# A change to a kernel

A Trainium2 kernel in raw Bass. Each change is traced through the code before it is run; then its result is given, and at the end why.

## The inputs

From the reference program:

~~~python
D_MODEL = 1024
BATCH = 1
SEQ = 128
DEPTH = 2
DEC_BATCH = 1
DEC_SEQ = 1024
PAST_LEN = 128
GRID_W = 64
N_MIXERS = 2
N_DIFF_LAYERS = (DEPTH + 1) // 2
N_GQA_LAYERS = DEPTH // 2
DIFF_HEADS = 8
DIFF_HEAD_DIM = 64
DIFF_WIDTH = DIFF_HEADS * 2 * DIFF_HEAD_DIM
GQA_HEADS = 16
GQA_KV_HEADS = 4
GQA_GROUP = GQA_HEADS // GQA_KV_HEADS
GQA_HEAD_DIM = 64
GQA_Q_WIDTH = GQA_HEADS * GQA_HEAD_DIM
GQA_KV_WIDTH = GQA_KV_HEADS * GQA_HEAD_DIM
ROPE_DIM = 64
ROPE_THETA = 10000.0
D_FF = 2816
CONV_WIDTH = 3
Q_BLOCK = 128
NORM_EPS = 1e-6
N_MOD = 6
kernel_name = "hybrid_diffattn_gqa_convffn_dit_step"
_drawn_inputs = setup_inputs
def setup_inputs(seed: int = 0) -> dict:
    key = jax.random.key(seed)
    ks = jax.random.split(key, 25)
    nrm = lambda k, shape: jax.random.normal(k, shape, jnp.float32)
    dh2 = 2 * DIFF_HEAD_DIM
    return {
        "x_prompt": nrm(ks[0], (BATCH, SEQ, D_MODEL)),
        "x_sample": nrm(ks[1], (DEC_BATCH, DEC_SEQ, D_MODEL)),
        "cache_k_diff": nrm(ks[2], (DEC_BATCH, N_DIFF_LAYERS, DIFF_HEADS, PAST_LEN, dh2)),
        "cache_v_diff": nrm(ks[3], (DEC_BATCH, N_DIFF_LAYERS, DIFF_HEADS, PAST_LEN, dh2)),
        "cache_k_gqa": nrm(ks[4], (DEC_BATCH, N_GQA_LAYERS, GQA_KV_HEADS, PAST_LEN, GQA_HEAD_DIM)),
        "cache_v_gqa": nrm(ks[5], (DEC_BATCH, N_GQA_LAYERS, GQA_KV_HEADS, PAST_LEN, GQA_HEAD_DIM)),
        "c": nrm(ks[6], (DEC_BATCH, D_MODEL)),
        "c_ctx": nrm(ks[7], (D_MODEL,)),
        "mod_w": nrm(ks[8], (DEPTH, D_MODEL, N_MOD * D_MODEL)) * D_MODEL ** -0.5,
        "mod_b": nrm(ks[9], (DEPTH, N_MOD * D_MODEL)) * 0.02,
        "norm_attn": 1.0 + 0.05 * nrm(ks[10], (DEPTH, D_MODEL)),
        "norm_ffn": 1.0 + 0.05 * nrm(ks[11], (DEPTH, D_MODEL)),
        "w_qkv_diff": nrm(ks[12], (N_DIFF_LAYERS, D_MODEL, 3 * DIFF_WIDTH)) * D_MODEL ** -0.5,
        "w_o_diff": nrm(ks[13], (N_DIFF_LAYERS, DIFF_WIDTH, D_MODEL)) * DIFF_WIDTH ** -0.5,
        "lambda_diff": 0.1 * nrm(ks[14], (N_DIFF_LAYERS, 4, DIFF_HEAD_DIM)),
        "subln_diff": 1.0 + 0.05 * nrm(ks[15], (N_DIFF_LAYERS, dh2)),
        "w_qkv_gqa": nrm(ks[16], (N_GQA_LAYERS, D_MODEL, GQA_Q_WIDTH + 2 * GQA_KV_WIDTH)) * D_MODEL ** -0.5,
        "w_o_gqa": nrm(ks[17], (N_GQA_LAYERS, GQA_Q_WIDTH, D_MODEL)) * GQA_Q_WIDTH ** -0.5,
        "q_norm_gqa": 1.0 + 0.05 * nrm(ks[18], (N_GQA_LAYERS, GQA_HEAD_DIM)),
        "k_norm_gqa": 1.0 + 0.05 * nrm(ks[19], (N_GQA_LAYERS, GQA_HEAD_DIM)),
        "w_up": nrm(ks[20], (DEPTH, D_MODEL, 2 * D_FF)) * D_MODEL ** -0.5,
        "conv_w": nrm(ks[21], (DEPTH, CONV_WIDTH, 2 * D_FF)) * CONV_WIDTH ** -0.5,
        "conv_b": nrm(ks[22], (DEPTH, 2 * D_FF)) * 0.02,
        "w_down": nrm(ks[23], (DEPTH, D_FF, D_MODEL)) * D_FF ** -0.5,
        "final_norm": 1.0 + 0.05 * nrm(ks[24], (D_MODEL,)),
    }
def setup_inputs(seed=0):
    import zlib
    import numpy as np
    out = dict(_drawn_inputs(seed))
    spreads = {}
    factors = {'cache_k_gqa': 5.487, 'cache_v_gqa': 5.064, 'q_norm_gqa': 8.0, 'conv_b': 3.801}
    for name, (base, spread) in spreads.items():
        noise = np.random.default_rng([zlib.crc32(name.encode()), seed]).standard_normal(out[name].shape)
        drawn = base * np.exp(spread * noise) if base else spread * noise
        out[name] = __import__('jax').numpy.asarray(drawn.astype(out[name].dtype))
    for name, factor in factors.items():
        out[name] = (out[name] * factor).astype(out[name].dtype)
    return out
~~~

## The kernel

This version passes the check below. Parts that the changes do not touch are left out, as marked.

~~~python
from collections import namedtuple
from contextlib import ExitStack
import numpy as np
import concourse.bass as bass
from concourse import mybir
F32 = mybir.dt.float32
F32R = mybir.dt.float32r
ALU = mybir.AluOpType
ACT = mybir.ActivationFunctionType
AX = mybir.AxisListType
P = 128
D = 1024
KC = D // P
NS = 1024
NP = 128
T = NS + NP
TT = T // P
NB = 384
NN = T // NB
# ... lines 20 to 22 left out
HEADS = 8
DH = 64
# ... lines 25 to 45 left out
class Ring:
# ... lines 47 to 49 left out
        self.before, self.per_head, self.head = before, per_head, head
        self.index = 0 if head is None else head
    def bank(self, name):
        return WORK + (self.before + self.names[name]) % 2
    def earlier(self, name):
        return self.index * (self.per_head // 2) + (self.before + self.names[name]) // 2
    def done(self, name):
        return self.index * self.per_head + self.before + self.names[name] + 1
# ... lines 58 to 61 left out
    def wait_read(self, eng, free, name):
        eng.wait_ge(*self.read(free, name))
    def read(self, free, name):
        return free[self.bank(name)], self.earlier(name) + 1
# ... lines 66 to 83 left out
def build(nc, a):
# ... lines 85 to 87 left out
    with ctx:
# ... lines 89 to 92 left out
        g.ones_v = sb("ones_v", [P, 1])
        g.ones_h = sb("ones_h", [P, 2])
        g.half = sb("half", [P, 16])
        g.par = sb("par", [P, 5 * P])
        g.mod = sb("mod", [P, 2 * NMOD, 2])
        g.sc = sb("sc", [P, KC, 32])
        g.coef = sb("coef", [P, 4, KC, 2])
# ... lines 100 to 105 stand in the diff
        g.wl = sb("wl", [P, 2, KC, P], F32R)
        g.one = sb("one", [P, 1])
        g.oh_save = nc.dram_tensor("oh_save", [HEADS, P, T], F32, kind="Internal").ap()
        g.ol_save = nc.dram_tensor("ol_save", [HEADS, P, T], F32, kind="Internal").ap()
        with ExitStack() as s:
            g.x = s.enter_context(nc.sbuf_tensor("x_a", [P, KC, T], F32))
            phase_input(g)
        for layer in range(2):
            with ExitStack() as s:
                (phase_diff_attention, phase_gqa_attention)[layer](g)
            with ExitStack() as s:
                g.x = s.enter_context(nc.sbuf_tensor(f"x_{layer}", [P, KC, T], F32))
# ... lines 118 to 142 left out
    pe.matmul(out, w_lo, m_hi, start=False, stop=False)
    return pe.matmul(out, w_hi, m_lo, start=False, stop=stop)
def linear_bank(g, pe, bank, wh, wl, n):
    for k in range(KC):
        last = product(pe, g.PS[:, bank, 0:NB], wh[:, k, :], wl[:, k, :], g.Hh[:, k, n * NB:(n + 1) * NB],
# ... lines 148 to 150 left out
def load_out_weights(g, eng, layer, m, sem):
# ... lines 152 to 154 left out
    rows = g.a.w_o_gqa[0].rearrange("(p u i d) n -> u d p i n", p=2, u=2, i=4)
    for u in range(2):
        for p in range(2):
            eng.dma_start(g.wr[u * DH:(u + 1) * DH, m % 2, 4 * p:4 * p + 4, :],
                          rows[u, :, p, :, m * P:(m + 1) * P]).then_inc(sem, 16)
def first_out_weights(g, sp, b, layer):
    load_out_weights(g, sp, layer, 0, b.wo_in0)
    load_out_weights(g, sp, layer, 1, b.wo_in1)
def first_out_weights_hi(g, act, b, layer, m):
    act.wait_ge((b.wo_in0, b.wo_in1)[m], 16 * OUT_DMAS[layer])
    act.activation(g.wh[:, m, :, :], g.wr[:, m, :, :], ACT.Copy).then_inc(b.wo_hi, 1)
def first_out_weights_lo(g, pool, b, m):
    pool.wait_ge(b.wo_hi, m + 1)
    pool.tensor_tensor(g.wl[:, m, :, :], g.wr[:, m, :, :], g.wh[:, m, :, :].bitcast(F32), ALU.subtract).then_inc(b.wo_lo, 1)
OUT_LOADS = 16 * 2 * (HEADS - 1)
def load_outputs(g, sp, b):
    for k in range(HEADS - 1):
        sp.dma_start(g.Hh[:, k, :].bitcast(F32), g.oh_save[k]).then_inc(b.o_in, 16)
        sp.dma_start(g.Hl[:, k, :].bitcast(F32), g.ol_save[k]).then_inc(b.o_in, 16)
def store_output(g, pool, b, h, p, last, y, start):
    t0, n = PAIRS[p]
# ... lines 176 to 180 left out
    else:
        hi, lo = b.yh[:, 0:n * P], b.yl[:, 0:n * P]
        pool.wait_ge(b.y_out, 16 * pieces + 16)
    pool.tensor_tensor(hi, y, g.one[:, :].to_broadcast([P, n * P]), ALU.mult).then_inc(b.y_split, 1)
    pool.wait_ge(b.y_split, pieces + start + 1)
    pool.tensor_tensor(lo, y, hi.bitcast(F32), ALU.subtract).then_inc(b.y_split, 1)
    if not last:
        pool.wait_ge(b.y_split, pieces + start + 2)
        for save, part in ((g.oh_save, hi), (g.ol_save, lo)):
            pool.dma_start(save[bass.ds(h, 1), :, cols].rearrange("o p t -> (o p) t"), part.bitcast(F32)).then_inc(b.y_out, 16)
# ... lines 191 to 204 left out
    def __init__(self, g, b, index, which, order, stat_banks, full=None):
        self.g, self.b, self.index, self.which, self.order = g, b, index, which, order
# ... lines 207 to 213 left out
        self.full = full
# ... lines 215 to 230 left out
        done = sums_before(self.order, e)
# ... lines 232 to 303 left out
def phase_input(g):
# ... lines 305 to 317 left out
    with stack, nc.Block() as block:
        @block.sync
        def _(sp):
# ... lines 321 to 339 left out
            sp.dma_start(b.lrow[:, :, :].rearrange("p a d -> p (a d)"),
                         a.lambda_diff.rearrange("l a d -> (l a d)").partition_broadcast(P)).then_inc(b.lam_in, 16)
# ... lines 342 to 352 left out
        def _(act):
# ... lines 354 to 366 left out
            for j in range(2):
                act.wait_ge(w_in[j], 16)
                act.activation(g.wh[:, j, :, :], g.wr[:, j, :, :], ACT.Copy).then_inc(b.w_hi, 1)
# ... lines 370 to 372 left out
            act.activation(b.mrow[:, :], PS[:, 2, :], ACT.Copy).then_inc(b.mod_row, 1)
# ... lines 374 to 377 left out
        def _(pool):
            pool.memset(b.rows[:, :, :], 0.0).then_inc(b.zeroed, 1)
# ... lines 380 to 392 left out
            pool.memset(g.ones_h[0:DH, 0:1], 1.0 / DH).then_inc(b.const, 1)
            pool.wait_ge(b.const, 9)
            pool.memset(g.ones_h[DH:P, 1:2], 1.0 / DH).then_inc(b.const, 1)
# ... lines 396 to 451 left out
        def _(dve):
# ... lines 453 to 466 left out
            def guard(n):
                dve.wait_ge(b.x_sq, 3 * n + 3)
                dve.tensor_scalar(b.ms[:, n, :], b.ss[:, 3 * n:3 * n + 3], 1.0 / D, EPS, ALU.mult, ALU.add).then_inc(b.ms_d, 1)
# ... lines 470 to 488 left out
def phase_trunk(g, layer):
# ... lines 490 to 510 left out
    with stack, nc.Block() as block:
        @block.sync
        def _(sp):
# ... lines 514 to 540 left out
            if nx:
# ... lines 542 to 548 left out
                sp.wait_ge(b.saved, 16 * NN)
        @block.scalar
        def _(act):
            def out_hi(m):
                act.wait_ge(w_in[m % 2], cw * (m // 2))
                act.wait_ge(b.wo_mm, WO_END[m - 2])
                act.activation(g.wh[:, m % 2, :, :], g.wr[:, m % 2, :, :], ACT.Copy).then_inc(b.w_hi, 1)
            def w_hi(i, j, fresh=False):
# ... lines 557 to 561 left out
                act.activation(g.wh[:, j % 2, :, :], g.wr[:, j % 2, :, :], ACT.Copy).then_inc(b.w_hi, 1)
# ... lines 563 to 583 left out
            def body(i, first, last):
                for j in range(4):
# ... lines 586 to 591 left out
                    act.activation(u[:, 2 + NS:2 + NS + NP], PS[:, s + 2, NS - 2 * NB:NB], ACT.Copy).then_inc(b.up_out, 1)
# ... lines 593 to 597 left out
                    if j >= 2:
# ... lines 599 to 603 left out
                        act.activation(b.ah[:, k, NS:T], b.c[:, 2 * k + 1, NS + 1:PADT], ACT.Copy).then_inc(b.a_hi, 1)
                    if j == 2:
                        act.wait_ge(b.d_in, 16 * (i + 1))
                        act.activation(b.dh[:, :, :], b.dr[:, :, :], ACT.Copy).then_inc(b.d_hi, 1)
            def next_hi(j):
                act.wait_ge(w_in[j], 3 * cw + 16 * (2 * GROUPS + 1 + j))
                act.wait_ge(b.up_mm, 4 * (GROUPS - 1) + 3 + j)
                act.activation(g.wh[:, j, :, :], g.wr[:, j, :, :], ACT.Copy).then_inc(b.w_hi, 1)
# ... lines 612 to 624 left out
        def _(pool):
# ... lines 626 to 647 left out
            def body(i, first, last):
                for j in range(4):
                    if not (last and j >= 2):
                        w_lo(i + (j + 2) // 4, (j + 2) % 4)
                    if j >= 2:
# ... lines 653 to 655 left out
                        pool.tensor_tensor(b.al[:, k, NS:T], b.c[:, 2 * k + 1, NS + 1:PADT],
                                           b.ah[:, k, NS:T].bitcast(F32), ALU.subtract).then_inc(b.a_lo, 1)
# ... lines 658 to 675 left out
        def _(pe):
# ... lines 677 to 714 left out
            def down_part(i, first_x, fresh=False, count=4):
                if first_x == 0:
                    pe.wait_ge(b.a_lo, 2 * i + 2)
                    pe.wait_ge(b.d_lo, i + 1)
                    if fresh:
                        pe.wait_ge(b.xr_d, KC * NN)
# ... lines 721 to 758 left out
        def _(dve):
            def conv(i, j, step):
# ... lines 761 to 765 left out
                if step == 0:
                    dve.wait_ge(b.up_out, 4 * i + j + 1)
                    dve.tensor_scalar(c, u[:, 0:PADT], tap(0), bias, ALU.mult, ALU.add).then_inc(b.conv, 1)
                else:
                    dve.wait_ge(b.conv, n + step)
                    dve.scalar_tensor_tensor(c, u[:, step:step + PADT], tap(step), c, ALU.mult, ALU.add).then_inc(b.conv, 1)
            def mult(i, j):
# ... lines 773 to 849 left out
def phase_final(g):
# ... lines 851 to 854 left out
    y_out = [b.y_out0, b.y_out1]
    with stack, nc.Block() as block:
        @block.tensor
        def _(pe):
            for t in range(TT):
                if t >= 4:
                    pe.wait_ge(b.y_d, t - 3)
# ... lines 862 to 868 left out
        def _(act):
            act.dma_start(b.w[:, :], a.final_norm.partition_broadcast(P)).then_inc(b.w_in, 16)
# ... lines 871 to 881 left out
        def _(dve):
            dve.wait_ge(b.w_in, 16)
            def mean(t):
                dve.wait_ge(b.sq_d, t + 1)
                dve.tensor_scalar(b.ms[:, t:t + 1], b.ss[:, t:t + 1], 1.0 / D, EPS, ALU.mult, ALU.add).then_inc(b.ms_d, 1)
            mean(0)
            for t in range(TT):
# ... lines 889 to 891 left out
                if t >= 2:
                    dve.wait_ge(y_out[t % 2], 16 * (t // 2))
                dve.scalar_tensor_tensor(two(b.y[:, t % 2, :]), tile(t), b.r[:, t:t + 1], two(b.w[:, :]), ALU.mult,
                                         ALU.mult).then_inc(b.y_d, 1)
        @block.sync
        def _(sp):
            for t in range(TT):
                sp.wait_ge(b.y_d, t + 1)
                dst = a.y_sample[0, t * P:(t + 1) * P, :] if t < QT else a.y_prompt[0, :, :]
                sp.dma_start(dst, b.y[:, t % 2, :]).then_inc(y_out[t % 2], 16)
# ... lines 902 to 933 left out
PAIRS = [(0, 2), (2, 2), (4, 2), (6, 2), (8, 1)]
# ... lines 935 to 940 left out
def phase_diff_attention(g):
# ... lines 942 to 955 left out
    free = {WORK: b.free0, WORK + 1: b.free1}
# ... lines 957 to 967 left out
        tiles = [("T", s - 1, i) for i in range(len(groups_of(s - 1)))]
        if s == STEPS - 1:
            last = tiles + [("PV", 4), ("ST", 3), ("ST", 4)] + [("W+",)] * ahead2 + [("BC", 3), ("BC", 4)]
# ... lines 971 to 987 left out
    def load_slice(eng, h, k):
        s = h + 1
        rows = a.mod_w[s // 3, k * P:(k + 1) * P, mod_columns(s)]
        eng.dma_start(b.mw[:, :, :].rearrange("p j n -> p (j n)"), rows[:, 0:1024]).then_inc(b.mw_in, 16)
        eng.dma_start(g.wr[:, 1, :, :].rearrange("p k n -> p (k n)"), rows[:, 1024:2048]).then_inc(b.mw_in, 16)
# ... lines 993 to 1003 left out
    with stack, nc.Block() as block:
        @block.sync
        def _(sp):
# ... lines 1007 to 1043 left out
            def body(h, ring, ahead, ahead2):
# ... lines 1045 to 1048 left out
                if h.index:
                    sp.wait_ge(b.full, BEFORE[h.index - 1] + USES[h.index - 1].index(("PV", 4)) + 1)
# ... lines 1051 to 1054 left out
                if not ahead:
                    sp.wait_ge(b.y_out, 32 * len(PAIRS) * (HEADS - 1) + 16)
# ... lines 1057 to 1068 left out
            sp.wait_ge(b.o_in, OUT_LOADS)
# ... lines 1070 to 1072 left out
        def _(act):
            def w_hi(h, x):
                act.wait_ge(b.w_in, 16 * (unit(h, x) - 1))
                act.activation(g.wh[:, slot(h, x), :, :], g.wr[:, 0, :, :], ACT.Copy).then_inc(b.w_hi, 1)
            def copy_out(ring, use, dst, cols, parts=1, scale=1.0):
                act.wait_ge(b.full, ring.done(use))
                src = PS[:, ring.bank(use), 0:cols]
                act.activation(dst, src.rearrange("p (n t) -> p n t", n=parts) if parts > 1 else src, ACT.Copy, scale=scale)\
                    .then_inc(free[ring.bank(use)], 1)
            def project(ring, use, x, n):
                dst, off = {"k": (b.k, PAST), "q": (b.q, 0), "v": (b.vt, 0)}[x]
                dst, scale = dst[:, off + n * NB:off + (n + 1) * NB], SCALE if x == "q" else 1.0
                if ring is None:
                    act.activation(dst, PS[:, AHEAD[use], 0:NB], ACT.Copy, scale=scale).then_inc(b.ahead, 1)
                else:
                    copy_out(ring, use, dst, NB, scale=scale)
            def softmax(h, t):
                for m in range(2):
                    e = b.e0[:, t % 2, :] if m == 0 else b.e1[:, :]
                    act.wait_ge(b.nmax, 2 * (TILES * h.index + t) + m + 1)
                    act.activation(like_banks(e, t), banks(g, m, t), ACT.Exp, bias=b.nb[:, m:m + 1],
                                   accum_out=b.l[:, m:m + 1]).then_inc(b.exp, 1)
            def outputs(ring, h, p):
# ... lines 1096 to 1098 left out
                act.wait_ge(b.full, ring.done(("PV", p)))
# ... lines 1100 to 1169 left out
        def _(pool):
# ... lines 1171 to 1181 left out
            def first(ring):
                pool.memset(b.v[:, KW // P - 1, :], 0.0).then_inc(b.v_out, 16)
                for i in range(Y0):
                    pool.memset(b.y[:, 0, i:i + 1], 0.0).then_inc(b.y_split, 1)
                pool.dma_start(b.sin[:, :], a.rope_sin).then_inc(b.y_out, 16)
# ... lines 1187 to 1203 left out
            pool.wait_ge(b.y_split, 2 * len(PAIRS) * HEADS + Y0)
        @block.tensor
        def _(pe):
            def project(ring, use, h, x, n):
# ... lines 1208 to 1210 left out
                linear_bank(g, pe, ring.bank(use), g.wh[:, slot(h, x)], g.wl[:, slot(h, x)], n).then_inc(b.full, 1)
            def do(ring, h, use):
                what, bank = use[0], ring.bank(use)
# ... lines 1214 to 1249 left out
                elif what == "PV":
                    t0, n = PAIRS[use[1]]
# ... lines 1252 to 1257 left out
                    nk = keys(t0) // P
# ... lines 1259 to 1261 left out
                elif what == "ST":
                    p = use[1]
                    ring.wait_read(pe, free, ("PV", p))
                    for i in range(PAIRS[p][1]):
                        last = pe.matmul(out[:, i:i + 1], b.sq[:, p % 2, i * P:(i + 1) * P], g.ones_v[:, :], start=True, stop=True)
                elif what == "BC":
                    p = use[1]
                    pe.wait_ge(b.r_d, len(PAIRS) * h.index + p + 1)
# ... lines 1270 to 1273 left out
            def scores_by_rows(h, t):
# ... lines 1275 to 1277 left out
                if h.index or t:
                    pe.wait_ge(b.exp, 2 * (TILES * h.index + t))
                for n, key, width in spans:
                    for x, (q, k) in enumerate(((b.nqh, b.nkh), (b.nql, b.nkh), (b.nqh, b.nkl))):
                        for m in range(2):
# ... lines 1283 to 1285 left out
                            if n == spans[-1][0] and x == 2:
                                done.then_inc(b.s_mm, 1)
# ... lines 1288 to 1308 left out
        def _(dve):
# ... lines 1310 to 1322 left out
            dve.wait_ge(b.y_out, 16)
            dve.tensor_scalar(b.wsub[:, :], g.par[:, PC_SUB:PC_SUB + 1], 1.0 - LAMBDA_INIT, None, ALU.mult).then_inc(b.sub, 1)
            dve.wait_ge(b.sub, 1)
            def maxima(h, t):
                for m in range(2):
                    dve.wait_ge(b.s_mm, 2 * (TILES * h.index + t) + m + 1)
                    dve.reduce_max(b.nb[:, m:m + 1], banks(g, m, t), AX.XY if t < QT else AX.X, negate=True).then_inc(b.nmax, 1)
            def combine(h, t):
                link = Chain(dve, b.soft, 3 * (TILES * h.index + t))
                e0, e1 = b.e0[:, t % 2, 0:keys(t)], b.e1[:, 0:keys(t)]
                dve.wait_ge(b.exp, 2 * (TILES * h.index + t) + 2)
                link(dve.reciprocal(b.rl[:, :], b.l[:, 1:2]))
                link(dve.scalar_tensor_tensor(b.c2[:, :], b.l[:, 0:1], b.rl[:, :], g.lam[:, 0:1], ALU.mult, ALU.mult))
                dve.scalar_tensor_tensor(e0, e1, b.c2[:, :], e0, ALU.mult, ALU.add).then_inc(b.prob, 1)
                link(dve.scalar_tensor_tensor(b.el[:, t:t + 1], b.l[:, 0:1], EPS, b.l[:, 0:1], ALU.mult, ALU.mult))
            def mean_square(ring, p):
                (t0, n), use = PAIRS[p], ("ST", p)
                dve.wait_ge(b.full, ring.done(use))
                dve.tensor_tensor(b.ms[:, p, 0:n], b.el[:, t0:t0 + n], PS[:, ring.bank(use), 0:n], ALU.add)\
                    .then_inc(free[ring.bank(use)], 1)
            def normalise(ring, h, p):
                n, use = PAIRS[p][1] * P, ("BC", p)
                dve.wait_ge(b.full, ring.done(use))
                dve.wait_ge(b.y_split, 2 * (len(PAIRS) * h.index + p) + Y0 - 2)
                dve.scalar_tensor_tensor(b.y[:, (h.odd + p) % 2, 0:n], b.o[:, p % 2, 0:n], b.wsub[:, :], PS[:, ring.bank(use), 0:n],
                                         ALU.mult, ALU.mult).then_inc(free[ring.bank(use)], 1)
            def accumulate(ring, h, k):
# ... lines 1350 to 1357 left out
                done.then_inc(free[ring.bank(use)], 1)
# ... lines 1359 to 1364 left out
            def body(h, ring, ahead, ahead2):
# ... lines 1366 to 1382 left out
                if h.index < SLICES:
                    dve.wait_ge(b.full, ring.done(("MT",)))
                    add_mod_bias(g, dve, h.index + 1, PS[:, ring.bank(("MT",)), :]).then_inc(free[ring.bank(("MT",))], 1)
# ... lines 1386 to 1396 left out
def broadcast_heads(g, pe, out, r):
    for m in range(2):
        last = pe.matmul(out[m * DH:(m + 1) * DH, :], r[:, m:m + 1].to_broadcast([P, DH]), g.ident[:, :], start=True, stop=True)
    return last
def load_gqa_weights(g, eng, x, slot, sem):
    w, dst = chunks(g.a.w_qkv_gqa[0]), g.wr[:, slot, :, :]
    if x[0] == "Q":
        for u in range(2):
            col = DH * x[1] + 4 * DH * (x[1] // 4) + 4 * DH * u
            eng.dma_start(dst[:, :, u * DH:(u + 1) * DH], w[:, :, col:col + DH]).then_inc(sem, 16)
# ... lines 1407 to 1410 left out
def gqa_filler(j, s):
    if s in PAIR_AT:
        return [("PV", j, PAIR_AT[s])]
    if j < HEADS - 1 and s in (0, 1, 3):
        return [("Q", j + 1, (0, 1, 3).index(s))]
# ... lines 1416 to 1420 left out
def gqa_transposes(j, s):
    return [("T", j, s - 1, m, i) for m in range(2) for i in range(len(groups_of(s - 1)))] if s else []
# ... lines 1423 to 1431 left out
def gqa_place(use):
    if use[0] == "T":
# ... lines 1434 to 1436 left out
    return "C" if use[0] == "PV" and use[2] == len(PAIRS) - 1 else "F"
class Places:
    def __init__(self, uses):
        self.index, self.prior, self.place, count = {}, {}, {}, {}
        for i, (use, place) in enumerate(uses):
            assert use not in self.index
            self.index[use], self.place[use], self.prior[use] = i, place, count.get(place, 0)
            count[place] = count.get(place, 0) + 1
    def done(self, use):
        return self.index[use] + 1
    def wait_free(self, eng, free, use):
        if self.prior[use]:
            eng.wait_ge(free[self.place[use]], self.prior[use])
    def wait_read(self, eng, free, use):
        eng.wait_ge(free[self.place[use]], self.prior[use] + 1)
    def number(self, use):
        return {"F": WORK, "C": WORK + 1}.get(self.place[use], self.place[use])
    def bank(self, g, use):
        return g.PS[:, self.number(use), :]
    def rows(self, g, use, n):
        return g.PS[:, self.number(use), 0:n * P].rearrange("p (c q) -> p c q", c=n)
def phase_gqa_attention(g):
    nc, a, PS = g.nc, g.a, g.PS
    b, stack = scope(g, "ga", {
# ... lines 1461 to 1474 stand in the diff
    ko = early[:, 2 * KW + T:2 * KW + T + 2 * P].rearrange("p (u t) -> p u t", u=2)
    ck = early[:, 2 * KW + T + 2 * P:2 * KW + T + 4 * P].rearrange("p (u t) -> p u t", u=2)
    ksq, krot = b.e[:, 0, :], b.e[:, 1, 0:NS]
    UNITS = [("K", 0), ("Q", 0), ("K", 1), ("V", 0), ("V", 1)] + [("Q", j) for j in range(1, HEADS)]
    unit = {x: i for i, x in enumerate(UNITS)}
    FIRST = [("K", 0, 2), ("Q", 0, 2), ("K", 1, 0), ("K", 1, 1), ("K", 1, 2),
             ("V", 0, 0), ("V", 0, 1), ("V", 0, 2), ("V", 1, 0), ("vt", 0, 0), ("vt", 0, 1), ("vt", 0, 2), ("V", 1, 1), ("V", 1, 2),
             ("vt", 1, 0), ("vt", 1, 1), ("vt", 1, 2)]
    AHEAD = [u for n in range(2) for u in (("K", 0, n), ("Q", 0, n))]
    AHEAD_BANK = {("K", 0, 0): 3, ("Q", 0, 0): 5, ("K", 0, 1): 4, ("Q", 0, 1): 7}
    ring = Places([(u, "FC"[i % 2]) for i, u in enumerate(FIRST)]
                  + [(u, gqa_place(u)) for j in range(HEADS) for s in range(STEPS) for u in gqa_transposes(j, s) + gqa_filler(j, s)])
    SIDE = {u: i + 1 for i, u in enumerate(["ck", "KS0", "KB0", "QS0", "KS1", "ko0", "KB1", "ko1"])}
    ROPE_END = {("K", 0): 5, ("Q", 0): 10, ("K", 1): 15}
    ROPE_END.update({("Q", j): 15 + 5 * j for j in range(1, HEADS)})
    ROPE_AT = {4: (0,), 6: (1, 2), 8: (3, 4)}
    MEAN = {("K", 0): 1, ("Q", 0): 2, ("K", 1): 3}
    MEAN.update({("Q", j): 3 + j for j in range(1, HEADS)})
    def loaded(x):
        same = [u for u in UNITS[2:unit[x] + 1] if unit[u] % 2 == unit[x] % 2]
        return 16 * sum(2 if u[0] == "Q" else 1 for u in same)
    with stack, nc.Block() as block:
        @block.sync
        def _(sp):
# ... lines 1499 to 1508 left out
            def swap_queries(j):
                if j == 0:
                    sp.wait_ge(b.ahead, len(AHEAD))
                else:
                    ring.wait_read(sp, free, ("Q", j, 1))
                ring.wait_read(sp, free, ("Q", j, 2))
                if j:
                    sp.wait_ge(b.rope, ROPE_END["Q", j - 1])
                rope_swap(sp, b.rot[:, :], b.q[:, 0:NS], b.swap)
            def new_keys(p):
                sp.wait_ge(b.ko_d, p + 1)
                for m in range(2):
                    sp.dma_start(a.new_k_gqa[0, 0, 2 * p + m], ko[:, p, m * DH:(m + 1) * DH]).then_inc(b.k_st, 16)
            def new_values(p):
# ... lines 1523 to 1528 stand in the diff
                for m in range(2):
                    sp.dma_start(ck[:, p, m * DH:(m + 1) * DH], a.cache_k_gqa[0, 0, 2 * p + m]).then_inc(b.ck_in, 16)
            sp.dma_start(b.cos[:, :], a.rope_cos).then_inc(b.tab, 16)
            swap_keys(0)
            for p in range(2):
                for m in range(2):
                    sp.dma_start(b.v[:, p, 0, m * DH:(m + 1) * DH], a.cache_v_gqa[0, 0, 2 * p + m]).then_inc(b.cv_in, 16)
            load_w(("V", 1))
            swap_queries(0)
            load_w(("Q", 1))
            new_keys(0)
            swap_keys(1)
            load_w(("Q", 2))
            new_values(0)
            new_keys(1)
            new_values(1)
# ... lines 1545 to 1555 stand in the diff
            sp.wait_ge(b.k_st, 16 * 4)
            sp.wait_ge(b.v_st, 16 * 4)
        @block.scalar
        def _(act):
            def w_hi(x):
                i = unit[x]
                act.wait_ge(w_in[i % 2], loaded(x))
                act.wait_ge(b.full, ring.done(UNITS[i - 2] + (NN - 1,)))
                act.activation(g.wh[:, i % 2, :, :], g.wr[:, i % 2, :, :], ACT.Copy).then_inc(b.w_hi, 1)
            def copy_out(use, dst, cols, parts=1):
                act.wait_ge(b.full, ring.done(use))
                src = ring.bank(g, use)[:, 0:cols]
                act.activation(dst, src.rearrange("p (n t) -> p n t", n=parts) if parts > 1 else src, ACT.Copy)\
                    .then_inc(free[ring.place[use]], 1)
            def source(use):
# ... lines 1571 to 1573 left out
                return ring.bank(g, use)[:, 0:NB], free[ring.place[use]]
            def keys_out(p, n):
# ... lines 1576 to 1580 left out
                act.activation(k[p][:, PAST + n * NB:PAST + (n + 1) * NB], src, ACT.Copy).then_inc(sem, 1)
            def queries_out(j, n):
                cols = slice(n * NB, (n + 1) * NB)
                src, sem = source(("Q", j, n))
                if j and n == 0:
                    act.wait_ge(b.rope, ROPE_END["Q", j - 1])
# ... lines 1587 to 1596 left out
            def side_out(name, dst, cols, sem):
                act.wait_ge(b.side, SIDE[name])
                act.activation(dst, PS[:, 4, cols], ACT.Copy).then_inc(sem, 1)
            def softmax(j, t):
                for m in range(2):
                    if t:
                        act.wait_ge(b.full, ring.done(("T", j, t - 1, m, len(groups_of(t - 1)) - 1)))
                    elif j:
                        act.wait_ge(b.full, ring.done(("T", j - 1, QT, m, 0)))
                    act.wait_ge(b.nmax, 2 * (TILES * j + t) + m + 1)
                    act.activation(like_banks(b.e[:, m, :], t), banks(g, m, t), ACT.Exp, bias=b.nb[:, m:m + 1],
                                   scale=b.r[:, j % 2, t, m:m + 1], accum_out=b.l[:, t % 4, m:m + 1]).then_inc(b.exp, 1)
            def filler_out(use):
                if use[0] == "Q":
                    queries_out(*use[1:])
                if use[0] == "PV":
                    j, p = use[1:]
                    n, done = PAIRS[p][1] * P, len(PAIRS) * j + p
# ... lines 1615 to 1622 stand in the diff
                queries_out(0, n)
            keys_out(0, 2)
            w_hi(("K", 1))
            for p in range(2):
                side_out("ck", k[p][:, 0:PAST], slice(p * P, (p + 1) * P), b.ck_d)
            queries_out(0, 2)
            w_hi(("V", 0))
            for n in range(NN):
# ... lines 1631 to 1636 left out
            w_hi(("Q", 1))
# ... lines 1638 to 1647 left out
            for j in range(HEADS):
                for s in range(STEPS):
# ... lines 1650 to 1654 left out
                    for use in gqa_transposes(j, s):
                        if use not in gqa_on_vector(j, s):
                            m, t, (c0, n) = use[3], use[2], groups_of(use[2])[use[4]]
                            act.wait_ge(b.full, ring.done(use))
                            act.activation(b.pt[:, m, c0:c0 + n, (t % 2) * P:(t % 2 + 1) * P], ring.rows(g, use, n), ACT.Copy)\
                                .then_inc(free[ring.place[use]], 1)
# ... lines 1661 to 1664 left out
                    if j + 2 < HEADS and s == 4:
                        w_hi(("Q", j + 2))
# ... lines 1667 to 1670 left out
        def _(pool):
# ... lines 1672 to 1684 left out
            def store(j, p):
                done = len(PAIRS) * j + p
                pool.wait_ge(b.y_d, done + 1)
                store_output(g, pool, b, j, p, j == HEADS - 1, b.y[:, done % 2, :], 0)
            pool.dma_start(b.sin[:, :], a.rope_sin).then_inc(b.y_out, 16)
# ... lines 1690 to 1708 left out
            pool.wait_ge(b.y_split, 2 * len(PAIRS) * HEADS)
        @block.tensor
        def _(pe):
# ... lines 1712 to 1722 left out
            def key_roots(p):
# ... lines 1724 to 1726 left out
                for t in range(TT):
                    last = broadcast_heads(g, pe, PS[:, 1 + t // 3, (t % 3) * P:(t % 3 + 1) * P], b.rk[:, p, t, :])
# ... lines 1729 to 1733 left out
            def value_rows(p, i):
# ... lines 1735 to 1737 left out
                for c in range(3):
                    t = 3 * i + c
                    last = pe.transpose(ring.bank(g, use)[:, c * P:(c + 1) * P], vt[p][:, t * P:(t + 1) * P], g.ident[:, :])
                last.then_inc(b.full, 1)
            def scores(j, t):
                p = j // 4
                spans = [(n, n * NB, NB) for n in range(NN)] if t < QT else [(0, NKEY, P)]
                if t == 0:
                    pe.wait_ge(b.rope, ROPE_END["Q", j])
                    if j == 4:
                        pe.wait_ge(b.rope, ROPE_END["K", 1])
                if j or t:
                    pe.wait_ge(b.exp, 2 * (TILES * j + t))
                for n, key, width in spans:
                    if t:
                        ring.wait_read(pe, free, ("T", j, t - 1, 0, n))
                    for x, (q, kk) in enumerate(((b.nqh, b.nkh), (b.nql, b.nkh), (b.nqh, b.nkl))):
                        for m in range(2):
                            r = slice(m * DH, (m + 1) * DH)
                            done = pe.matmul(PS[:, 3 * m + n, 0:width], q[r, j % 2, t * P:(t + 1) * P], kk[r, p, key:key + width],
                                             start=x == 0, stop=x == 2)
                            if n == spans[-1][0] and x == 2:
                                done.then_inc(b.s_mm, 1)
            def tile_transposes(use):
                _, j, t, m, i = use
                if i == 0:
                    pe.wait_ge(b.exp, 2 * (TILES * j + t) + m + 1)
                ring.wait_free(pe, free, use)
                c0, n = groups_of(t)[i]
                out = ring.rows(g, use, n)
                for c in range(n):
                    last = pe.transpose(out[:, c, :], b.e[:, m, (c0 + c) * P:(c0 + c + 1) * P], g.ident[:, :])
                last.then_inc(b.full, 1)
            def weighted_values(j, p):
# ... lines 1772 to 1787 stand in the diff
                                         b.pt[:, m, c, 0:n * P], start=c == 0, stop=c == nk - 1)
                last.then_inc(b.full, 1)
            project(("K", 0), 2)
            pe.wait_ge(b.ahead, 3)
            pe.wait_ge(b.ck_in, 16 * 4)
            for p in range(2):
                last = pe.transpose(PS[:, 4, p * P:(p + 1) * P], ck[:, p, :], g.ident[:, :])
            last.then_inc(b.side, 1)
            pe.wait_ge(b.ahead, len(AHEAD))
            project(("Q", 0), 2)
            mean_squares(PS[:, 0, 0:2 * TT], ksq, 2 * NN - 1).then_inc(b.side, 1)
            project(("K", 1), 0)
            key_roots(0)
            mean_squares(PS[:, 5, 0:2 * TT], b.sq, 2 * NN).then_inc(b.side, 1)
# ... lines 1802 to 1805 left out
            mean_squares(PS[:, 0, 0:2 * TT], ksq, 3 * NN).then_inc(b.side, 1)
# ... lines 1807 to 1817 left out
            pe.wait_ge(b.normed, 2 * NN)
# ... lines 1819 to 1822 left out
            for j in range(HEADS):
                for s in range(STEPS):
# ... lines 1825 to 1833 left out
                    for use in gqa_filler(j, s):
                        if use[0] == "Q":
                            project(use[:2], use[2])
                        elif use[0] == "QS":
                            ring.wait_free(pe, free, use)
                            mean_squares(ring.bank(g, use)[:, 0:2 * TT], b.sq, 3 * NN + NN * use[1]).then_inc(b.full, 1)
# ... lines 1840 to 1842 left out
        def _(dve):
# ... lines 1844 to 1848 left out
            def rope(x, steps):
                link = Chain(dve, b.rope, ROPE_END[x] - ROPE_STEPS + steps[0])
                i = x[1]
                for step in steps:
# ... lines 1853 to 1856 left out
                    else:
                        rotate_step(step, link, dve, b.q, b.nql[:, i % 2, :], b.nqh[:, i % 2, :], 0, T, b.cos, b.sin, b.rot[:, :])
# ... lines 1859 to 1861 left out
            def normal_keys(p):
                dve.wait_ge(b.side, SIDE[f"KB{p}"])
                for n in range(NN):
                    s = slice(PAST + n * NB, PAST + (n + 1) * NB)
                    dve.scalar_tensor_tensor(k[p][:, s], k[p][:, s], g.par[:, PC_KN:PC_KN + 1], PS[:, 1 + n, 0:NB], ALU.mult,
                                             ALU.mult).then_inc(b.normed, 1)
            def maxima(j, t):
                for m in range(2):
                    c = 2 * (TILES * j + t) + m + 1
                    dve.wait_ge(b.s_mm, c)
                    dve.reduce_max(b.nm[:, m:m + 1], banks(g, m, t), AX.XY if t < QT else AX.X, negate=True).then_inc(b.mx, 1)
                    if t == 0 and m == 0:
                        dve.wait_ge(b.r_d, MEAN["Q", j])
                    dve.wait_ge(b.mx, c)
                    dve.tensor_tensor(b.nb[:, m:m + 1], b.nm[:, m:m + 1], b.r[:, j % 2, t, m:m + 1], ALU.mult).then_inc(b.nmax, 1)
# ... lines 1877 to 1889 stand in the diff
            key_guard(0)
            normal_keys(0)
            dve.wait_ge(b.side, SIDE["QS0"])
            guard(("Q", 0), PS[:, 5, 0:2 * TT]).then_inc(b.ms_d, 1)
            dve.wait_ge(b.ck_d, 2)
            rope(("K", 0), range(ROPE_STEPS))
            key_guard(1)
            rope(("Q", 0), range(ROPE_STEPS))
# ... lines 1898 to 1900 left out
            for j in range(HEADS):
                for s in range(STEPS):
                    uses = gqa_on_vector(j, s)
                    def rows_out(use):
                        t, m, (c0, n) = use[2], use[3], groups_of(use[2])[use[4]]
                        dve.wait_ge(b.full, ring.done(use))
                        dve.tensor_copy(b.pt[:, m, c0:c0 + n, (t % 2) * P:(t % 2 + 1) * P], ring.rows(g, use, n))\
                            .then_inc(free[ring.place[use]], 1)
                    if (j, s) == (0, 1):
                        dve.wait_ge(b.k_st, 16 * 4)
                    for use in gqa_previous(j, s):
                        if use[0] == "QS":
                            dve.wait_ge(b.full, ring.done(use))
                            guard(("Q", use[1]), ring.bank(g, use)[:, 0:2 * TT]).then_inc(free[ring.place[use]], 1)
                    for use in uses:
                        rows_out(use)
                    if s in PAIR_AT:
                        sums(j, PAIR_AT[s])
                    if 0 < s < TILES:
# ... lines 1920 to 1927 stand in the diff
            divide(HEADS - 1, len(PAIRS) - 1)
INPUTS = ["x_prompt", "x_sample", "cache_k_diff", "cache_v_diff", "cache_k_gqa", "cache_v_gqa", "c", "c_ctx", "mod_w",
          "mod_b", "norm_attn", "norm_ffn", "w_qkv_diff", "w_o_diff", "lambda_diff", "subln_diff", "w_qkv_gqa",
          "w_o_gqa", "q_norm_gqa", "k_norm_gqa", "w_up", "conv_w", "conv_b", "w_down", "final_norm"]
OUTPUTS = {"y_prompt": (1, NP, D), "y_sample": (1, NS, D), "new_k_diff": (1, 1, 8, NP, P), "new_v_diff": (1, 1, 8, NP, P),
           "new_k_gqa": (1, 1, 4, NP, DH), "new_v_gqa": (1, 1, 4, NP, DH)}
def kernel(**inputs):
# ... lines 1935 to 1939 left out
    tensors = {n: nc.dram_tensor(n, v.shape, F32, kind="ExternalInput").ap() for n, v in arrays.items()}
    for n, shape in OUTPUTS.items():
        tensors[n] = nc.dram_tensor(n, shape, F32, kind="ExternalOutput").ap()
# ... lines 1943 to 1945 left out
~~~

## The check

Each version is built for the chip and then run in the instruction-level simulator with its race detector on. The run must end, and the outputs must be finite and agree with the reference within bounds. A version can fail by a data race, a semaphore race, a deadlock, NaN or inf, wrong values, a read of memory that it has not written, or a refusal by the build. The simulator fills memory that was never written with NaN and refuses most reads of bytes that still belong to an earlier tile.

## Change 1, to the kernel above

~~~diff
--- before.py
+++ after.py
@@ -100,6 +100,7 @@
         g.lam = sb("lam", [P, 4])
         g.Hh = sb("Hh", [P, KC, T], F32R)
         g.Hl = sb("Hl", [P, KC, T], F32R)
+        g.rl_rows = nc.dram_tensor("rl_rows", [2, 2, 2, P], F32, kind="Internal").ap()
         g.x_save = nc.dram_tensor("x_save", [P, KC, T], F32, kind="Internal").ap()
         g.wr = sb("wr", [P, 2, KC, P])
         g.wh = sb("wh", [P, 2, KC, P], F32R)
@@ -1461,14 +1462,13 @@
         "cos": ([P, NS], F32), "sin": ([P, NS], F32), "q": ([P, T], F32), "rot": ([P, NS], F32), "sq": ([P, T], F32),
         "nqh": ([P, 2, T], F32R), "nql": ([P, 2, T], F32R), "nkh": ([P, 2, KW], F32R), "nkl": ([P, 2, KW], F32R),
         "v": ([P, 2, KW // P, P], F32), "e": ([P, 2, NKEY], F32), "pt": ([P, 2, TT, 2 * P], F32),
-        "yb": ([P, 2, 2 * P], F32), "y": ([P, 2, 2 * P], F32), "yh": ([P, 2 * P], F32R), "yl": ([P, 2 * P], F32R),
+        "yb": ([P, 2 * P], F32), "rb": ([P, 2, 2 * P], F32), "y": ([P, 2, 2 * P], F32), "yh": ([P, 2 * P], F32R), "yl": ([P, 2 * P], F32R),
         "nm": ([P, 2], F32), "nb": ([P, 2], F32), "l": ([P, 4, 2], F32), "rl": ([P, 2, 2], F32), "wq": ([P, 1], F32),
         "ms": ([P, TT, 2], F32), "rk": ([P, 2, TT, 2], F32), "r": ([P, 2, TT, 2], F32)},
         "tab w_in0 w_in1 w_hi w_lo free0 free1 full free2 free3 free4 ahead side sq_d ck_in ck_d cv_in ko_d v_st k_st ms_d r_d normed kswap swap rope"
-        " s_mm mx nmax exp rl_d pv_out y_d y_split y_out wq_d wo_in0 wo_in1 wo_hi wo_lo o_in")
+        " s_mm mx nmax exp rl_d rl_out rl_in pv_out y_d y_split y_out wq_d wo_in0 wo_in1 wo_hi wo_lo o_in")
     free = {"F": b.free0, "C": b.free1, 0: b.free2, 1: b.free3, 2: b.free4}
     w_in = [b.w_in0, b.w_in1]
-    BC0 = 2 * P
     early = b.pt[:, :, :, :].rearrange("p m c q -> p (m c q)")
     k = [early[:, p * KW:(p + 1) * KW] for p in range(2)]
     vt = [early[:, 2 * KW:2 * KW + T], early[:, 0:T]]
@@ -1523,6 +1523,20 @@
                 ring.wait_read(sp, free, ("vt", p, 2))
                 for m in range(2):
                     sp.dma_start(a.new_v_gqa[0, 0, 2 * p + m], b.v[:, p, KW // P - 1, m * DH:(m + 1) * DH]).then_inc(b.v_st, 16)
+            def spread_sums(j, p):
+                n, done = PAIRS[p][1], len(PAIRS) * j + p
+                sp.wait_ge(b.rl_d, done + 1)
+                if done >= 2:
+                    sp.wait_ge(b.rl_in, 32 * (done - 1))
+                rows = g.rl_rows[done % 2]
+                sp.dma_start(rows.rearrange("m i q -> q (m i)"), b.rl[:, :, :].rearrange("p m i -> p (m i)"),
+                             allow_slow_non_contiguous=True).then_inc(b.rl_out, 16)
+                if done >= 2:
+                    sp.wait_ge(b.y_d, done - 1)
+                sp.wait_ge(b.rl_out, 16 * done + 16)
+                for m in range(2):
+                    sp.dma_start(b.rb[m * DH:(m + 1) * DH, done % 2, 0:n * P],
+                                 rows[m, 0:n].rearrange("i q -> (i q)").partition_broadcast(DH)).then_inc(b.rl_in, 16)
             load_w(("K", 1))
             load_w(("V", 0))
             for p in range(2):
@@ -1545,11 +1559,15 @@
             for j in range(HEADS):
                 if j + 3 < HEADS:
                     load_w(("Q", j + 3))
+                spread_sums(j, 0)
                 if j + 1 < HEADS:
                     swap_queries(j + 1)
-            sp.wait_ge(b.w_lo, len(UNITS) - 2)
-            sp.wait_ge(b.full, ring.done(("Q", HEADS - 1, NN - 1)))
-            first_out_weights(g, sp, b, 1)
+                for p in range(1, len(PAIRS)):
+                    if (j, p) == (HEADS - 1, 1):
+                        sp.wait_ge(b.w_lo, len(UNITS) - 2)
+                        sp.wait_ge(b.full, ring.done(("Q", HEADS - 1, NN - 1)))
+                        first_out_weights(g, sp, b, 1)
+                    spread_sums(j, p)
             sp.wait_ge(b.y_out, 32 * len(PAIRS) * (HEADS - 1) + 16)
             load_outputs(g, sp, b)
             sp.wait_ge(b.o_in, OUT_LOADS)
@@ -1615,8 +1633,7 @@
                     act.wait_ge(b.full, ring.done(use))
                     if done:
                         act.wait_ge(b.y_d, done)
-                    act.activation(b.yb[:, :, 0:n], ring.bank(g, use).rearrange("p (a t) -> p a t", a=2)[:, :, 0:n],
-                                   ACT.Copy).then_inc(free[ring.place[use]], 1)
+                    act.activation(b.yb[:, 0:n], ring.bank(g, use)[:, 0:n], ACT.Copy).then_inc(free[ring.place[use]], 1)
             act.wait_ge(b.wq_d, 1)
             for n in range(2):
                 keys_out(0, n)
@@ -1772,16 +1789,12 @@
                 use, (t0, n) = ("PV", j, p), PAIRS[p]
                 out = ring.bank(g, use)
                 ring.wait_free(pe, free, use)
-                pe.wait_ge(b.rl_d, len(PAIRS) * j + p + 1)
-                for i in range(n):
-                    broadcast_heads(g, pe, out[:, BC0 + i * P:BC0 + (i + 1) * P], b.rl[:, i, :])
                 if p == 0 and j % 4 == 0:
                     pe.wait_ge(b.cv_in, 16 * 4)
                 t, nk = t0 + n - 1, keys(t0) // P
                 for c in range(nk):
-                    if nk == 1:
-                        ring.wait_read(pe, free, ("T", j, t, 0, 0))
                     if c % 3 == 0:
+                        ring.wait_read(pe, free, ("T", j, t, 0, c // 3))
                         ring.wait_read(pe, free, ("T", j, t, 1, c // 3))
                     for m in range(2):
                         last = pe.matmul(out[m * DH:(m + 1) * DH, 0:n * P], b.v[:, j // 4, value_chunk(t0, c), m * DH:(m + 1) * DH],
@@ -1877,13 +1890,16 @@
             def sums(j, p):
                 t0, n = PAIRS[p]
                 dve.wait_ge(b.exp, 2 * (TILES * j + t0 + n))
-                dve.reciprocal(b.rl[:, 0:n, :], b.l[:, t0 % 4:t0 % 4 + n, :]).then_inc(b.rl_d, 1)
+                if j or p:
+                    dve.wait_ge(b.rl_out, 16 * (len(PAIRS) * j + p))
+                dve.reciprocal(b.rl[:, :, 0:n], b.l[:, t0 % 4:t0 % 4 + n, :].rearrange("p i m -> p m i")).then_inc(b.rl_d, 1)
             def divide(j, p):
                 n, done = PAIRS[p][1] * P, len(PAIRS) * j + p
                 ring.wait_read(dve, free, ("PV", j, p))
+                dve.wait_ge(b.rl_in, 32 * (done + 1))
                 if done >= 2:
                     dve.wait_ge(b.y_split, 2 * (done - 1))
-                dve.tensor_tensor(b.y[:, done % 2, 0:n], b.yb[:, 0, 0:n], b.yb[:, 1, 0:n], ALU.mult).then_inc(b.y_d, 1)
+                dve.tensor_tensor(b.y[:, done % 2, 0:n], b.yb[:, 0:n], b.rb[:, done % 2, 0:n], ALU.mult).then_inc(b.y_d, 1)
             dve.tensor_scalar(b.wq[:, :], g.par[:, PC_QN:PC_QN + 1], SCALE, None, ALU.mult).then_inc(b.wq_d, 1)
             dve.wait_ge(b.tab, 16)
             dve.wait_ge(b.y_out, 16)
@@ -1920,8 +1936,10 @@
                         maxima(j, s)
                     if s == TILES and j + 1 < HEADS:
                         maxima(j + 1, 0)
+                    if s == 1 and j:
+                        divide(j - 1, len(PAIRS) - 1)
                     for use in gqa_previous(j, s):
-                        if use[0] == "PV":
+                        if use[0] == "PV" and s:
                             divide(*use[1:])
                     if j + 1 < HEADS and s in ROPE_AT:
                         rope(("Q", j + 1), ROPE_AT[s])
~~~

### Trace

1. The diff, hunk by hunk.
- `g.rl_rows`: a new Internal DRAM tensor [2,2,2,P], indexed slot, m, i, q.
- Scope: `yb` goes from [P,2,256] to [P,256]. `rb` [P,2,256] is new, as are semaphores `rl_out` and `rl_in`. `BC0` is gone. SBUF grows by 1 KiB per partition.
- `spread_sums` on sp: a DMA from `rl` to DRAM (`rl_out` +16), then two DMAs from DRAM to `rb` (`rl_in` +32 per pair).
- The sp head loop calls `spread_sums` five times per head, with the output-weight loads moved inside it.
- Scalar copies only columns 0:n of the PV bank into `yb`.
- PE loses its `rl_d` wait and `broadcast_heads`, and gains a wait on (T, m=0) for each c%3.
- `sums` writes `rl` as [m, i] and waits on `rl_out`. `divide` waits on `rl_in` and reads `yb` and `rb`.
- Vector's `divide` of the last pair moves from step 0 of the next head to step 1.

2. Shapes. `rows.rearrange("m i q -> q (m i)")` has strides m=256 and i=128, so (m i) is one dimension of 4 with step 128. The SBUF side, `b.rl` as p (m i), is [128,4] contiguous. Both sides hold 128x4 elements. The load of `rows[m, 0:n]` gives n*128 contiguous floats, repeated over 64 partitions into `rb[m*64:(m+1)*64, slot, 0:n*128]`. A DMA source may repeat. Row m*DH+d then holds 1/l for head m at query i*P+q, and the PV output also puts head m in rows m*DH onwards. The values match.

3. Does the n=1 pair (p=4) read unwritten `rl`? The store moves all four columns. `sums(0,0)` has n=2 and writes all four, so column i=1 is stale but defined, and the load takes only `0:n`. Nothing unwritten is read.

4. Reuse of `rl`. Let done = 5j+p. `sums` number done waits `rl_out >= 16*done`, which is the store of done-1 finished. sp waits `rl_out >= 16*done+16` before it moves on, so only one store is ever outstanding on that semaphore. For done=0 there is no wait and no earlier store. That semaphore counts cleanly.

5. Reuse of `rb` and of the DRAM slot. Loads for done go to slot done%2 after `y_d >= done-1`, so divide number done-2 has ended: done=2 needs y_d 1, done=4 needs y_d 3. The store into the DRAM slot waits `rl_in >= 32*(done-1)`, meant as the loads of done-2 landed. Whether that count can be reached by other loads is taken up in step 8.

6. PE after the removal. The lost `rl_d` wait also implied `exp` through the pair's last tile. The transposes behind `pt` wait on `exp` themselves, and the reads of `pt` are now gated on (T, j, t, 0, c//3) and (T, j, t, 1, c//3). For the prompt tile nk=1, so c=0 covers the removed `nk == 1` line. Columns 256:512 of the PV bank are no longer written or read. `b.rl` has no PE reader left.

7. Could sp and Vector block each other? `divide(j,0)` needs loads that sp issues before `swap_queries(j+1)`, so they do not depend on the swap. The steps of `PAIR_AT` are not printed, but are bounded. Tile s-1 is transposed at step s, and `s == TILES` is reached, so pair 3 (last tile 7) cannot precede step 8 and pair 4 (tile 8) cannot precede step 9. The map holds one pair per step. The new `and s` guard, with the explicit divide at s == 1, shows that pair 4 was handled as the previous step's use at s=0, so it sits at the last step. With STEPS=10 this gives pair 3 at 8 and pair 4 at 9. Scalar's copy of pair 4 needs y_d = 5j+4, which `divide(j,3)` gives at step 9. The next head's pair 0 needs the divide at step 1, before its own use. The moved weight loads wait on projections of head 7 made during head 6. No cycle appears in the printed lines.

8. Can `rl_in` be met by the wrong increments? Vector order decides when a later pair's loads may be issued, since they need `rl_d`. Pair 2's divide comes at step 7 and pair 3's sums at step 8, so `rl_in >= 96` was passed before loads 3 exist. Across heads, divide 4 (wait 160) is at step 1, while sums for done=5 follow the next head's tiles 0 and 1, not before step 2. Those waits, and sp's waits on earlier loads, are covered.

9. Step 9 of head 0 is different. Vector's body runs `sums(j, PAIR_AT[s])` first, giving sums(0,4), then `maxima(1,0)`, and only then the `gqa_previous` loop with `divide(0,3)`. So `rl_d` reaches 5 before `divide(0,3)` waits `rl_in >= 128`. sp, in `spread_sums(0,4)`, waits:
- `rl_d >= 5`, given by sums(0,4);
- `rl_in >= 96`, which covers loads 0 to 2 only;
- `y_d >= 3`, from divides 0, 1, 2 (the last at step 7);
- `rl_out >= 80`, its own store.
None of the four is on the counts that the two loads of pair 3 add. sp then issues pair 4's two loads on the same semaphore.

10. From `rl_in` at 96, four DMAs raise it next: 3/m=0, 3/m=1, 4/m=0, 4/m=1, each adding 16. `divide(0,3)` needs 32 more. Does the common sp queue order them? The Trainium skill's DMA page says completion is not FIFO per issuing engine, and that two DMAs in flight sharing one semaphore let an earlier wait pass through the later one's increments. Does the intervening store, waited on by `rl_out`, order them? It is a different DMA, and is taken here to prove nothing about loads 3. Nor do `maxima(1,0)` or the yb wait in `divide` involve `rl_in`. The race likely stands, in every head.

11. The consequence would be `divide(0,3)` reading `rb` slot 1 while loads 3 still write it, a data race resting on the same wait. In time loads 3 usually land first, so values would likely come out right. Only the ordering check exposes it.

12. Remaining places. `yb` is single, and Scalar waits `y_d >= done` before rewriting it. `y` keeps its `y_split` wait. The total of SBUF and the meaning of `allow_slow_non_contiguous` are not in the printed lines; 1 KiB of growth is small.

13. Weighing. The certain structural fault is that `rl_in` has two unordered pairs of increments at the wait for 128 (and 128+160j). It is met as a semaphore race, with the `rb` read as its by-product. Shapes, values and progress look sound. The forecast is a failure by semaphore race.

Verdict before the run: it fails with a semaphore race (chance of passing: 10 in 100).

### Result

The version passed the check. It also gave the right result on a Trainium2 chip.

## Why change 1 passed

A near version failed with a data race:

~~~text
RaceCondition: Single-core race (core 0)
READ(ga_pt) without proper synchronization with prior op WRITE(ga_pt) which is DVE instruction #1505, but this READ is only synchronized with DVE instructions through #1504.
Prior Instruction I-20715 : DVE TensorCopy wait:S[ga_full]>=68 out=[dt.float32@ga_pt_set+896:[[4608, 128], [256, 3], [1, 128]]] in=[dt.float32@psum_set+512:[[4096, 128], [1, 384]]]  update:S[ga_free3]++1
[cut]
~~~

From that version to this one:

~~~diff
--- before.py
+++ after.py
@@ -1794,7 +1794,6 @@
                 t, nk = t0 + n - 1, keys(t0) // P
                 for c in range(nk):
-                    if nk == 1:
-                        ring.wait_read(pe, free, ("T", j, t, 0, 0))
                     if c % 3 == 0:
+                        ring.wait_read(pe, free, ("T", j, t, 0, c // 3))
                         ring.wait_read(pe, free, ("T", j, t, 1, c // 3))
                     for m in range(2):
~~~

The part of change 1 most easily broken is the PE read of `b.pt`. In the original, `pe.wait_ge(b.rl_d, ...)` also protected it: on Vector, `rows_out(use)` precedes `sums(j, PAIR_AT[s])`, so a `rl_d` count followed that step's copies into `b.pt`. Removing the wait with `broadcast_heads` removed that cover.

The near version waited on `("T", j, t, 0, 0)` only for `nk == 1`. Its message names a DVE TensorCopy at offset 896 = 3*256+128: m=0, chunks 3 to 5, odd tile half, releasing `ga_free3`. The reader is the PV matmul, since the repair changes only the waits in front of it; it was ordered only through the preceding DVE instruction. Here `ring.wait_read(pe, free, ("T", j, t, 0, c // 3))` requires that copy at c=3. The rule, that a read must be synchronized with the prior write itself and not only with the instruction before it, comes from the message.

For the new row path, `rl_out` orders store before load, `rl_in` gates `divide`, and `y_d` gates reuse of `rb`. One margin needs its own argument: `divide(0, 3)` must not accept increments from pair 4's loads. Pair 3's loads were issued earlier, and a store round trip, waited for in full, precedes pair 4's, so the order does not rest on timing. One correct chip result does not prove that order.

The trace in hindsight. Step 13 went wrong: "The certain structural fault is that `rl_in` has two unordered pairs of increments". Steps 9 and 10 find no real gap under the DMA page's rule: the increments of the store that step 10 sets aside land, on all 16 engines, only after loads 3's writes. They rest on `divide(0,3)` following `sums(0,4)`, inferred because the previous-use helper is not printed, and on the assumption that the store proves nothing about loads 3. Step 7 argued the first from the printed guards; the second was never checked. The result contradicts the close of step 11, "Only the ordering check exposes it", because the race detector reported nothing. Certainty was unjustified: step 10 dismissed the waited store without checking what it covers.

Step 6 understated the removed wait: "The lost `rl_d` wait also implied `exp`". Vector's printed order, `rows_out(use)` before `sums`, shows it implied the `b.pt` copies too. The new m=0 wait for every `c // 3` was therefore the decisive line, yet step 13 gave it no weight.

To carry over. When a removed PE wait was signalled by Vector, list every earlier Vector write it covered and match each to a remaining wait, group by group. Where cumulative DMA counts may overlap, check whether the issuer waits in between for the full count of a later DMA on the same queue that uses all 16 engines.
